# A change to a kernel

A Trainium2 kernel in raw Bass. Each change is traced through the code before it is run; then its result is given, and at the end why.

## The inputs

From the reference program:

~~~python
D_MODEL = 1024
BATCH = 1
SEQ = 256
DEPTH = 1
DEC_BATCH = 8
DEC_SEQ = 1
PAST_LEN = 2048
PAGE_SIZE = 128
D_CONV = D_MODEL
CONV_W = 3
N_RET_HEADS = 4
RET_DK = D_MODEL // N_RET_HEADS
RET_DV = 2 * RET_DK
RET_QK = N_RET_HEADS * RET_DK
RET_VDIM = N_RET_HEADS * RET_DV
RET_CHUNK = 128
ROPE_BASE = 10000.0
N_EXPERTS = 32
TOP_K = 4
D_FF = D_MODEL
SWIGLU_ALPHA = 1.702
SWIGLU_LIMIT = 7.0
EXPERT_BLOCK = 128
NORM_EPS = 1e-5
SPLIT_WIDTHS = (D_CONV, D_CONV, D_CONV, RET_QK, RET_QK, RET_VDIM, RET_VDIM, D_MODEL, D_MODEL)
N_IN_COLS = sum(SPLIT_WIDTHS)
kernel_name = "hybrid_conv_retention_moe_step"
_drawn_inputs = setup_inputs
def setup_inputs(seed: int = 0) -> dict:
    key = jax.random.key(seed)
    ks = jax.random.split(key, 20)
    f32 = jnp.float32
    nrm = lambda k, s, sc: jax.random.normal(k, s, f32) * sc
    return {
        "x_prompt": nrm(ks[0], (BATCH, SEQ, D_MODEL), 1.0),
        "x_sample": nrm(ks[1], (DEC_BATCH, DEC_SEQ, D_MODEL), 1.0),
        "state_conv": nrm(ks[2], (DEPTH, DEC_BATCH, CONV_W - 1, D_CONV), 0.5),
        "state_ret": nrm(ks[3], (DEPTH, DEC_BATCH, N_RET_HEADS, RET_DK, RET_DV), 0.1),
        "norm1": 1.0 + nrm(ks[4], (DEPTH, D_MODEL), 0.02),
        "w_in": nrm(ks[5], (DEPTH, D_MODEL, N_IN_COLS), D_MODEL ** -0.5),
        "conv_w": nrm(ks[6], (DEPTH, CONV_W, D_CONV), CONV_W ** -0.5),
        "w_a": nrm(ks[7], (DEPTH, D_CONV, D_MODEL), D_CONV ** -0.5),
        "w_b": nrm(ks[8], (DEPTH, RET_VDIM, D_MODEL), RET_VDIM ** -0.5),
        "w_o": nrm(ks[9], (DEPTH, D_MODEL, D_MODEL), D_MODEL ** -0.5),
        "norm2": 1.0 + nrm(ks[10], (DEPTH, D_MODEL), 0.02),
        "w_router": nrm(ks[11], (DEPTH, D_MODEL, N_EXPERTS), D_MODEL ** -0.5),
        "b_router": nrm(ks[12], (DEPTH, N_EXPERTS), 0.01),
        "w_e1": nrm(ks[13], (DEPTH, N_EXPERTS, D_MODEL, 2 * D_FF), D_MODEL ** -0.5),
        "b_e1": nrm(ks[14], (DEPTH, N_EXPERTS, 2 * D_FF), 0.02),
        "w_e2": nrm(ks[15], (DEPTH, N_EXPERTS, D_FF, D_MODEL), D_FF ** -0.5),
        "b_e2": nrm(ks[16], (DEPTH, N_EXPERTS, D_MODEL), 0.02),
        "norm_f": 1.0 + nrm(ks[17], (D_MODEL,), 0.02),
    }
def setup_inputs(seed=0):
    import zlib
    import numpy as np
    out = dict(_drawn_inputs(seed))
    spreads = {}
    factors = {'b_router': 2.813, 'b_e1': 5.501, 'b_e2': 6.277, 'norm_f': 2.87}
    for name, (base, spread) in spreads.items():
        noise = np.random.default_rng([zlib.crc32(name.encode()), seed]).standard_normal(out[name].shape)
        drawn = base * np.exp(spread * noise) if base else spread * noise
        out[name] = __import__('jax').numpy.asarray(drawn.astype(out[name].dtype))
    for name, factor in factors.items():
        out[name] = (out[name] * factor).astype(out[name].dtype)
    return out
~~~

## The kernel

This version passes the check below. Parts that the changes do not touch are left out, as marked.

~~~python
import concourse.bass as bass
from concourse import mybir
from contextlib import ExitStack
import numpy as np
F32 = mybir.dt.float32
BF16 = mybir.dt.bfloat16
I32 = mybir.dt.int32
ALU = mybir.AluOpType
ACT = mybir.ActivationFunctionType
AX = mybir.AxisListType
D = 1024
LP = 256
NS = 8
T = LP + NS
TT = 3
ROWS = (128, 128, NS)
KD = D // 128
H = 4
DK = D // H
DV = 2 * DK
NV = DV // 128
PAST = 2048
E = 32
TOP = 4
SLOTS = 64
PAIRS = E // 2
MAX_ROUNDS = -(-T // SLOTS)
# ... lines 28 to 34 left out
Y_BANKS = (4, 2)
ADD_TILES = ((0, 0), (0, 1), (1, 0), (1, 1))
TILE_ORDER = (2, 0, 1)
SPLITS = ((0, 2, 0, D), (0, 0, 0, D), (1, 2, 0, D), (1, 0, 0, D),
          (0, 1, 0, D // 2), (0, 1, D // 2, D), (1, 1, 0, D // 2), (1, 1, D // 2, D))
RANKED = 4096.0
RING = 12
CH = 2048
MIXER_CHUNKS = 5 * RING
W1_CHUNKS = 4
W2_CHUNKS = W1_CHUNKS // 2
# ... lines 46 to 53 stand in the diff
C_KDEC = C_TRI + 128
C_SLOT = C_KDEC + 2 * H
C_THR = C_SLOT + SLOTS
C_PICK = C_THR + MAX_ROUNDS
C_COS = C_PICK + E + 2
C_SIN, C_COSK, C_SINK = C_COS + T, C_COS + 2 * T, C_COS + 3 * T
C_MASK = C_COS + 4 * T
N_CONST = C_MASK + H * LP
# ... lines 62 to 87 left out
    for part in range(3):
        c[32 * part:32 * part + E, C_PICK:C_PICK + E + 2] = np.eye(E)[:, np.arange(E + 2) % E]
    return c
def mixer_parts():
# ... lines 92 to 104 left out
    yield from columns("w_in", 0, W_GA + 512, ("proj", ("ga", 1), 3))
    for n, w, c in (("wa", "w_a", 0), ("gb", "w_in", W_GB)):
        for g in range(2):
            yield from columns(w, 0, c + 512 * g, ("proj", (n, g), 3))
    for g in range(2):
        for half in range(2):
# ... lines 111 to 116 stand in the diff
    return np.ascontiguousarray(np.stack(parts)).reshape(MIXER_CHUNKS, 128, CH)
def laid_out_experts(inputs):
    w1 = np.asarray(inputs["w_e1"][0]).reshape(PAIRS, 2 * W1_CHUNKS, W1_KS, 128, 2 * D).transpose(0, 1, 3, 2, 4)
    w2 = np.asarray(inputs["w_e2"][0]).reshape(PAIRS, 2 * W2_CHUNKS, W2_FS, 128, D).transpose(0, 1, 3, 2, 4)
    out = np.empty((PAIRS, PAIR_CHUNKS, 128, WIDE), np.float32)
# ... lines 122 to 124 left out
def laid_out_tail(inputs):
    p = np.arange(128)
    same_row = (p[:, None] % 32 == p[None, :] % 32).astype(np.float32)
# ... lines 128 to 130 left out
DEFERRED = (2, 3)
# ... lines 132 to 134 left out
def mixer_order():
    main = []
    def proj(name, work=3.6):
# ... lines 138 to 153 left out
    order, due, held, summed, ends = [], [], [], [], []
    now, last, n = 0.0, 0.0, 0
    values_at = {}
    for event, work in main:
# ... lines 158 to 175 left out
        if n < H * NS and n // NS in values_at and now - values_at[n // NS] > VALUES_TO_STEP \
# ... lines 177 to 180 left out
            last = now
# ... lines 182 to 187 left out
    at = {e: i for i, e in enumerate(order)}
# ... lines 189 to 209 left out
        elif what in ("rsT", "kt"):
            use(event, TURN_BANK)
        elif what in ("sc", "ss"):
            use(event, SUM_BANK)
        elif what in ("out", "st"):
# ... lines 215 to 233 left out
def build(nc, a, o):
    order = mixer_order()
    plan, uses = bank_plan(order)
    ctx = ExitStack()
    with ctx:
        def sb(name, shape, dt=F32):
            return ctx.enter_context(nc.sbuf_tensor(name, shape, dt))
        def sem(name):
            return ctx.enter_context(nc.semaphore(name))
        ring = sb("ring", [128, RING, CH])
        hx = sb("hx", [128, TT, D])
        cst = sb("cst", [128, N_CONST])
# ... lines 246 to 254 left out
        arena = sb("arena", [128, 21700])
        def view(at, *dims):
            n = int(np.prod(dims))
            assert at + n <= 21700
            v = arena[:, at:at + n]
            if len(dims) == 2:
                v = v.rearrange("p (a b) -> p a b", a=dims[0])
            if len(dims) == 3:
                v = v.rearrange("p (a b c) -> p a b c", a=dims[0], b=dims[1])
            return v
# ... lines 265 to 285 left out
        S = [view(17480 + 1024 * n, 2, DV) for n in range(3)]
        vb = [view(20552 + 512 * n, DV) for n in range(2)]
# ... lines 288 to 290 left out
        aT = view(11880, KD, T)
        ctok = view(14000, D)
# ... lines 293 to 337 stand in the diff
        ident = cst[:, C_ID:C_ID + 128]
        tri = cst[:, C_TRI:C_TRI + 128]
        slot_no = cst[:, C_SLOT:C_SLOT + SLOTS]
        def mask(h, n):
            return cst[:, C_MASK + h * LP:C_MASK + h * LP + n]
        v_kept_dram = nc.dram_tensor("v_kept", (len(DEFERRED), 128, 2, DV), F32, kind="Internal").ap()
# ... lines 344 to 349 stand in the diff
        emptied = [sem(f"emptied{n}") for n in range(8)]
        x_in = [sem(f"x_in{t}") for t in range(TT)]
# ... lines 352 to 359 left out
        gate_sig, st_out = sem("gate_sig"), sem("st_out")
# ... lines 361 to 364 left out
        S_scaled, S_new, S_read = sem("S_scaled"), sem("S_new"), sem("S_read")
        rq_half, rq_ready, rq_used = sem("rq_half"), sem("rq_ready"), sem("rq_used")
# ... lines 367 to 372 stand in the diff
        part_ready, rest_ready, parts_zero = sem("part_ready"), sem("rest_ready"), sem("parts_zero")
        h_decode, xps_ready = sem("h_decode"), sem("xps_ready")
# ... lines 375 to 380 left out
        up_done, g_clip, u_clip, sig_ready, ug_ready, act_ready = (sem("up_done"), sem("g_clip"), sem("u_clip"),
# ... lines 382 to 385 left out
        hs_zero, hs_ready, tail_in, pad_zero = sem("hs_zero"), sem("hs_ready"), sem("tail_in"), sem("pad_zero")
# ... lines 387 to 407 left out
        def was_filled(eng, name):
            bank, n = plan[name]
            eng.wait_ge(filled[bank], n)
# ... lines 411 to 414 left out
        def _(sp):
            sp.dma_start(hx[0:NS, 2, :], a["x_sample"][:, 0, :]).then_inc(x_in[2], 16)
            for t in range(2):
                sp.dma_start(hx[:, t, :], a["x_prompt"][0, 128 * t:128 * (t + 1), :]).then_inc(x_in[t], 16)
            def load_tables(n):
                c = slice(TABLE_PARTS[n], TABLE_PARTS[n + 1])
                sp.dma_start(cst[:, c], a["tables"][:, c]).then_inc(cst_in[n], 16)
            load_tables(0)
            sp.dma_start(prow[R_STATE:R_STATE + 2 * NS, :], a["state_conv"][0].rearrange("b w d -> (b w) d")).then_inc(prow_in, 16)
            sp.dma_start(prow[R_CONV:R_CONV + 3, :], a["conv_w"][0]).then_inc(prow_in, 16)
            sp.dma_start(prow[R_NORM:R_NORM + 1, :], a["norm1"]).then_inc(prow_in, 16)
            sp.dma_start(prow[R_NORM2:R_NORM2 + 1, :], a["norm2"]).then_inc(prow_in, 16)
            mixer = [last for *_, last in mixer_parts()]
            assert len(mixer) == MIXER_CHUNKS
            def slot_free(n):
                was_filled(sp, mixer[n])
            for n in range(MIXER_CHUNKS):
                if n >= RING:
                    slot_free(n - RING)
                sp.dma_start(ring[:, n % RING, :], w_mixer[n]).then_inc(chunk[n % RING], 16)
                if n in (1, 3):
                    load_tables(1 + n // 2)
            def used(it, n):
                if n < 2 * W1_CHUNKS:
                    e, part = divmod(n, W1_CHUNKS)
                    if part == W1_CHUNKS - 1:
                        sp.wait_ge(up_done, 2 * it + (e + 1))
                    else:
                        sp.wait_ge(chunk_used, COUNTED * it + ((W1_CHUNKS - 1) * e + part + 1))
                else:
                    e, part = divmod(n - 2 * W1_CHUNKS, W2_CHUNKS)
                    if part == W2_CHUNKS - 1:
# ... lines 447 to 481 stand in the diff
            sp.wait_ge(y_scaled, 1)
            sp.dma_start(o["y_prompt"][0, 0:128, :], hx[:, 0, :]).then_inc(y_out, 16)
            sp.wait_ge(y_scaled, 2)
            sp.dma_start(o["y_prompt"][0, 128:256, 0:512], hx[:, 1, 0:512]).then_inc(y_out, 16)
            sp.wait_ge(y_out, 16 * 7)
        @block.gpsimd
        def _(pool):
# ... lines 489 to 497 left out
            src = a["state_ret"][0]
            total = H * NS
            def load(n):
# ... lines 501 to 504 left out
                pool.dma_start(S[n % 3], src[b, h].rearrange("(k p) v -> p k v", p=128)).then_inc(S_in[n % 3], 16)
            def load_v(n):
# ... lines 507 to 511 left out
                pool.dma_start(vb[n % 2], v_dram[h, b:b + 1, :].to_broadcast([128, DV])).then_inc(vb_in[n % 2], 16)
            pool.wait_ge(xn_ready, TT)
            pool.dma_start(router[:, :, :], a["w_router"][0].rearrange("(k p) e -> p k e", p=128)).then_inc(router_in, 16)
            pool.dma_start(router_b[:, :], a["b_router"].to_broadcast([128, E])).then_inc(router_in, 16)
# ... lines 516 to 520 left out
            for n in range(total):
# ... lines 522 to 525 left out
                if n + 2 < total:
                    load_v(n + 2)
                if 3 <= n + 2 < total:
# ... lines 529 to 541 stand in the diff
                pool.dma_start(v_kept[i], v_kept_dram[i]).then_inc(kept_in, 16)
                pool.dma_start(k_kept[i], k_kept_dram[i]).then_inc(kept_in, 16)
            pool.wait_ge(merged_ready, KD)
            pool.tensor_copy(pick[:, :, :], cst[:, C_PICK:C_PICK + 2].rearrange("p (e o) -> p e o", o=1)
                             .to_broadcast([128, 2, SLOTS])).then_inc(pick_ready, 1)
            pool.memset(xps[:, :], 0.0).then_inc(parts_zero, 1)
            def rest(i):
                part, t, lo, hi = SPLITS[i]
                n = ROWS[t]
                pool.wait_ge(part_ready, i + 1)
                is_part = xp[:, t, part, lo:hi] if t < 2 else sample_part[0:n, part, :]
                if part == 0:
                    src, dst = xn2[t][0:n, lo:hi], xn2[t][0:n, lo:hi]
                else:
                    src, dst = xn2[t][0:n, lo:hi], xp[:, t, 2, lo:hi] if t < 2 else sample_part[0:n, 2, :]
                    pool.wait_ge(rest_ready, SPLITS.index((0, t, lo, hi)) + 1)
# ... lines 558 to 565 stand in the diff
            pool.wait_ge(rounds_ready, 1)
            rounds = pool.value_load(rounds_i[0:1, 0:1], min_val=1, max_val=MAX_ROUNDS)
            pool.wait_ge(routed, 1)
            with pool.Fori(0, rounds) as r:
                with pool.Fori(0, PAIRS) as pair:
# ... lines 571 to 575 left out
                    pool.tensor_copy(pick[:, :, :],
                                     cst[:, bass.ds(e + C_PICK, 2)].rearrange("p (e o) -> p e o", o=1)
                                     .to_broadcast([128, 2, SLOTS])).then_inc(pick_ready, 1)
                pool.wait_ge(cols_ready, PAIRS * (r + 1))
                pool.tensor_tensor(rg[:, 0, :, :], rg[:, 0, :, :],
                                   cst[:, C_THR + 1:C_THR + 2].rearrange("p (a o) -> p a o", a=1).to_broadcast([128, TT, E + 2]),
# ... lines 582 to 587 stand in the diff
            for primed in (xg_lo,):
                ac.sem_inc(primed, PRIMED)
# ... lines 590 to 602 left out
            for event in order:
# ... lines 604 to 622 left out
                if what == "v":
                    t = which[1]
                    bank = read(ac, event)
                    if t < 2:
                        if t == 0 and h >= 1:
                            if h - 1 in DEFERRED:
                                was_filled(ac, ("out", h - 1, 1))
                                ac.wait_ge(saved, 32 * (DEFERRED.index(h - 1) + 1))
# ... lines 631 to 660 left out
                elif what == "st":
                    for g in range(2):
                        use = ("st", h, g)
                        bank = read(ac, use)
                        if g == 0 and h >= 1:
                            ac.wait_ge(st_out, 16 * h)
# ... lines 667 to 669 left out
                    ac.dma_start(o["ret_prompt"][0, 0, h].rearrange("(k p) v -> p k v", p=128), st[:, :, :]).then_inc(st_out, 16)
# ... lines 671 to 682 left out
                elif what == "ct":
                    bank = read(ac, event)
                    if h == 0:
                        ac.wait_ge(st_out, 16 * (H - len(DEFERRED)))
# ... lines 687 to 692 left out
                elif what == "proj":
# ... lines 694 to 704 left out
                    elif name in ("ga", "gb"):
                        bank = read(ac, event)
                        if name == "ga" and j == 0:
                            ac.wait_ge(rT_ready, H - 1 + g)
                        if (name, g, j) == ("gb", 0, 0):
                            was_filled(ac, ("proj", ("wa", 1), 3))
                        dst = (gas if name == "ga" else gbs)[:, 4 * g + j, :]
                        empties(ac.activation(dst, bank[:, 0:T], ACT.Sigmoid), event)
            def norm2(t):
                n = ROWS[t]
                ac.activation(squares2[t][0:n, :], hx[0:n, t, :], ACT.Square, accum_out=stat[0:n, t:t + 1]).then_inc(sumsq2, 1)
                ac.wait_ge(mean2, TILE_ORDER.index(t) + 1)
                ac.activation(stat[:, 6 + t:7 + t], stat[:, 3 + t:4 + t], ACT.Sqrt).then_inc(root2, 1)
            def split(part, t, lo=0, hi=D):
# ... lines 719 to 723 left out
                dst = xp[:, t, part, lo:hi] if t < 2 else sample_part[0:n, part, :]
                ac.activation(dst, xn2[t][0:n, lo:hi], ACT.Copy).then_inc(part_ready, 1)
# ... lines 726 to 744 left out
            for part in range(3):
                ac.activation(xps[32 * part:32 * part + NS, :], sample_part[0:NS, part, :], ACT.Copy).then_inc(xps_ready, 1)
            ac.wait_ge(hs_zero, 1)
            for j in range(4):
                ac.activation(hs[32 * j:32 * j + NS, :], hx[0:NS, 2, 256 * j:256 * (j + 1)], ACT.Copy).then_inc(hs_ready, 1)
            for c in range(2):
                was_read(ac, ("wo", 1, c))
            norm2(1)
            split(0, 1, 0, D // 2)
            split(0, 1, D // 2, D)
            def low_half(g):
                ac.wait_ge(gathered, 2 * g + (1 + PRIMED))
# ... lines 757 to 763 stand in the diff
            state_half(0, 1)
            state_out(0)
            low_half(0)
            ac.wait_ge(below_max, 1)
            ac.activation(route[:, 3:6, :], route[:, 3:6, :], ACT.Exp).then_inc(gate_exp, 1)
# ... lines 769 to 774 left out
            rounds = ac.value_load(rounds_i[0:1, 0:1], min_val=1, max_val=MAX_ROUNDS)
            with ac.Fori(0, rounds) as r:
                with ac.Fori(0, PAIRS) as pair:
                    it = r * PAIRS + pair
                    ac.wait_ge(pg_turned, it + (1 + PRIMED))
                    ac.wait_ge(pad_zero, 1)
# ... lines 781 to 787 stand in the diff
                        ac.wait_ge(act_turned, 2 * it + e + 1)
                        ac.activation(actT[:, e, :], psum[TURN_BANKS[e]][:, :], ACT.Copy).then_inc(actT_ready, 1)
                    for e in range(2):
                        ac.wait_ge(down_done, 2 * it + e + 1)
                        ac.activation(ysb[SLOTS * e:SLOTS * (e + 1), 512:1024], psum[Y_BANKS[e]][64:128, :], ACT.Copy)\
                            .then_inc(y_hi_ready, 1)
            ac.activation(stat[:, 13:14], stat[:, 12:13], ACT.Sqrt)
            ac.wait_ge(added, ADDS * PAIRS * rounds + 1)
            ac.activation(squares3[:, 4, 0:256], hs[:, :], ACT.Square, accum_out=stat[:, 4:5]).then_inc(hs_squared, 1)
            for n, (t, c) in enumerate(ADD_TILES):
                ac.wait_ge(added, ADDS * PAIRS * rounds + (n + 2))
# ... lines 799 to 808 left out
                if n == 1:
                    ac.wait_ge(hs_summed, 1)
                    ac.activation(stat[:, 7:8], psum[3][:, 0:1], ACT.Sqrt, scale=1.0 / D, bias=stat[:, 15:16]).then_inc(hs_root, 1)
            ac.wait_ge(inv3, 2)
            ac.wait_ge(gained, 1)
            ac.activation(y_gained, y_gained, ACT.Copy, scale=stat[:, 11:12]).then_inc(y_last, 1)
# ... lines 815 to 821 stand in the diff
            for primed in (P_ready, xg_hi):
                v.sem_inc(primed, PRIMED)
# ... lines 824 to 828 left out
                v.wait_ge(dve, steps[0])
            def prepare_experts():
# ... lines 831 to 837 stand in the diff
                    own(v.memset(parts[3 * E:128, :], 0.0))
                    src = bias[0:E, :]
                    for part in range(3):
                        own(v.tensor_copy(bias_part[0:E, 0:n], src))
# ... lines 842 to 846 left out
                        src = bias_rest[0:E, 0:n]
                v.sem_inc(prepared, 1)
            def mean_to(src, dst, out_sem):
                v.tensor_scalar(dst, src, 1.0 / D, EPS, ALU.mult, ALU.add).then_inc(out_sem, 1)
# ... lines 851 to 869 left out
            v.tensor_copy(xsT[:, :, 0:NS], xnT[:, :, LP:T]).then_inc(xsT_ready, 1)
# ... lines 871 to 873 left out
            def rotate(event):
                _, (name, g), j = event
                dst, cs, sn = (qT, cos, sin) if name == "q" else (kT, cosk, sink)
# ... lines 877 to 885 left out
                v.tensor_tensor(dst[:, j - 1, :], rot[:, 0, :], rot[:, 1, :], ALU.subtract).then_inc(qk_ready, 1)
                v.tensor_tensor(dst[:, j, :], rot[:, 2, :], rot[:, 3, :], ALU.add).then_inc(qk_ready, 1)
# ... lines 888 to 1024 left out
            def logits(t):
# ... lines 1026 to 1045 left out
            for t in TILE_ORDER:
# ... lines 1047 to 1055 left out
                            turned(1, 0)
                else:
# ... lines 1058 to 1064 stand in the diff
                    own(logits(2))
                    empties(logits(0), "logits")
                    was_read(v, "logits")
# ... lines 1068 to 1074 left out
                    empties(v.tensor_tensor(hx[:, 1, 512:1024], hx[:, 1, 512:1024], bank[:, :], ALU.add), ("wo", 1, 1))
# ... lines 1076 to 1100 left out
            hot(P[:, 0:2, :], 0).then_inc(first_hot, 1)
            hot(P32, 1).then_inc(first_hot, 1)
# ... lines 1103 to 1109 left out
            hot(P[:, 4:6, :], 2).then_inc(P_ready, 1)
# ... lines 1111 to 1119 left out
            def high_half(g):
                v.wait_ge(gathered, 2 * g + (2 + PRIMED))
                v.tensor_copy(xgT[:, 4:8, :], psum[7][:, :].rearrange("p (k s) -> p k s", k=4)).then_inc(xg_hi, 1)
# ... lines 1123 to 1144 left out
            rounds = v.value_load(rounds_i[0:1, 0:1], min_val=1, max_val=MAX_ROUNDS)
            slots = slot_no.rearrange("p (o s) -> p o s", o=1).to_broadcast([128, 2 * TT, SLOTS])
            def per_slot(n):
                return rgc[:, n, :, :].rearrange("p t (e o) -> p (t e) o", o=1).to_broadcast([128, 2 * TT, SLOTS])
            def one_hots(g, it):
                v.wait_ge(cols_ready, g)
                v.wait_ge(gathered, 2 * g + PRIMED)
                v.tensor_tensor(P, slots, per_slot(0), ALU.is_equal).then_inc(P_ready, 1)
                v.wait_ge(P_ready, 2 * g + (1 + PRIMED))
                v.wait_ge(pg_turned, it + PRIMED)
                v.tensor_tensor(Pg, P, per_slot(1), ALU.mult).then_inc(P_ready, 1)
            def add_results(n):
                v.wait_ge(combined, ADDS * n + 1)
                v.tensor_tensor(hs[:, :], hs[:, :], psum[ADD_BANKS[0]][:, 0:256], ALU.add).then_inc(added, 1)
                for i, (t, c) in enumerate(ADD_TILES):
                    v.wait_ge(combined, ADDS * n + (i + 2))
                    v.tensor_tensor(hx[:, t, 512 * c:512 * (c + 1)], hx[:, t, 512 * c:512 * (c + 1)],
                                    psum[ADD_BANKS[i + 1]][:, :], ALU.add).then_inc(added, 1)
                v.wait_ge(added, ADDS * n + 2 * ADDS)
            def activate(it, e):
                v.wait_ge(up_done, 2 * it + (e + 1))
                v.tensor_scalar(gcl[:, e, :], psum[2 * e][:, :], LIMIT, None, ALU.min).then_inc(g_clip, 1)
                v.tensor_scalar(ucl[:, e, :], psum[2 * e + 1][:, :], LIMIT, -LIMIT, ALU.min, ALU.max).then_inc(u_clip, 1)
                v.wait_ge(g_clip, 2 * it + e + 1)
                v.wait_ge(u_clip, 2 * it + e + 1)
                v.scalar_tensor_tensor(ucl[:, e, :], ucl[:, e, :], 1.0, gcl[:, e, :], ALU.add, ALU.mult).then_inc(ug_ready, 1)
                v.wait_ge(ug_ready, 2 * it + e + 1)
                v.wait_ge(sig_ready, 2 * it + e + 1)
# ... lines 1173 to 1179 stand in the diff
                activate(it, 1)
                high_half(it + 1)
                for e in range(2):
                    v.wait_ge(down_done, 2 * it + e + 1)
                    v.tensor_copy(ysb[SLOTS * e:SLOTS * (e + 1), 0:512], psum[Y_BANKS[e]][0:64, :]).then_inc(y_ready, 1)
            with v.Fori(0, rounds) as r:
                expert_pair(r, 0, first=True)
                v.wait_ge(hs_ready, 4)
# ... lines 1188 to 1194 stand in the diff
            v.scalar_tensor_tensor(hs[:, :], hs[:, :], stat[:, 14:15], nfs, ALU.mult, ALU.mult).then_inc(hs_out, 1)
            for t, n in ((0, D), (1, D // 2)):
# ... lines 1197 to 1202 left out
        def _(pe):
            at = [0]
            for primed in (pg_turned, gathered, pick_read):
                pe.sem_inc(primed, PRIMED)
            def chunk_ready(n):
                pe.wait_ge(chunk[n % RING], 16 * (n // RING + 1))
            def weight(n, k):
                return ring[:, n % RING, 512 * k:512 * (k + 1)]
            first = {}
# ... lines 1212 to 1245 left out
            for event in order:
                what, *which = event
                if what == "proj":
# ... lines 1249 to 1252 left out
                    if (name, j) == (("wb", 0), 0):
                        pe.wait_ge(rT_ready, H)
# ... lines 1255 to 1378 left out
            def final_states(first, last):
                pe.wait_ge(kept_in, 32 * len(DEFERRED))
# ... lines 1381 to 1423 left out
            for b in (6, 7):
                pe.wait_ge(emptied[b], uses[b])
            pe.wait_ge(rest_ready, 4)
            pe.wait_ge(first_hot, 1)
            for half in range(2):
# ... lines 1429 to 1438 left out
                if half == 0:
                    pe.wait_ge(P_ready, 1 + PRIMED)
                    pe.wait_ge(xps_ready, 3)
                for k, out in outs:
                    ins = pe.matmul(out, xps[:, 128 * k:128 * (k + 1)], P[:, 4:6, :], start=False, stop=k % 4 == 3)
                ins.then_inc(gathered, 1)
# ... lines 1445 to 1451 stand in the diff
                pe.wait_ge(P_ready, 2 * g + (1 + PRIMED))
                pe.wait_ge(xg_lo, g + PRIMED)
                pe.wait_ge(xg_hi, g + PRIMED)
                for half in range(2):
                    for k in range(4 * half, 4 * half + 4):
# ... lines 1457 to 1463 left out
            def combine(n):
                pe.wait_ge(y_ready, 2 * n + 2)
                pe.wait_ge(y_hi_ready, 2 * n + 2)
                for j in range(4):
                    ins = pe.matmul(psum[ADD_BANKS[0]][32 * j:32 * (j + 1), 0:256], pgT[:, LP:LP + 32],
                                    ysb[:, 256 * j:256 * (j + 1)], start=True, stop=True)
                ins.then_inc(combined, 1)
# ... lines 1471 to 1486 stand in the diff
                            pe.wait_ge(xg_hi if k else xg_lo, g + (1 + PRIMED))
                        n = W1_CHUNKS * e + k // W1_KS
# ... lines 1489 to 1497 stand in the diff
                                    ins = pe.matmul(out, xgT[:, k, 64 * e:64 * (e + 1)],
                                                    held(n, 2 * D * (k % W1_KS) + c), start=False, stop=k == KD - 1)
                        if k >= 0 and k % W1_KS == W1_KS - 1:
                            ins.then_inc(up_done if k == KD - 1 else chunk_used, 1)
# ... lines 1502 to 1513 left out
                if first:
                    pe.wait_ge(kept_read, 2 * len(DEFERRED))
# ... lines 1516 to 1520 left out
                if first:
                    pe.wait_ge(emptied[2], uses[2])
# ... lines 1523 to 1527 left out
                for e in range(2):
                    pe.wait_ge(act_ready, 2 * it + e + 1)
                    for k in range(4):
# ... lines 1531 to 1539 stand in the diff
                    for f in range(KD):
                        n = 2 * W1_CHUNKS + W2_CHUNKS * e + f // W2_FS
                        if last and n == PAIR_CHUNKS - 1 and f < KD - 1:
                            pe.wait_ge(piece[f % W2_FS], 16 * r + 16)
# ... lines 1544 to 1564 stand in the diff
OUTPUTS = [("y_prompt", (1, LP, D)), ("y_sample", (NS, 1, D)), ("conv_prompt", (1, 1, 2, D)),
           ("ret_prompt", (1, 1, H, DK, DV)), ("conv_sample", (1, NS, 2, D)), ("ret_sample", (1, NS, H, DK, DV))]
# ... lines 1567 to 1580 left out
~~~

## The check

Each version is built for the chip and then run in the instruction-level simulator with its race detector on. The run must end, and the outputs must be finite and agree with the reference within bounds. A version can fail by a data race, a semaphore race, a deadlock, NaN or inf, wrong values, a read of memory that it has not written, or a refusal by the build. The simulator fills memory that was never written with NaN and refuses most reads of bytes that still belong to an earlier tile.

## Change 1, to the kernel above

~~~diff
--- before.py
+++ after.py
@@ -46,8 +46,11 @@
 W1_KS, W2_FS = KD // W1_CHUNKS, KD // W2_CHUNKS
 PAIR_CHUNKS = 2 * (W1_CHUNKS + W2_CHUNKS)
 WIDE = W1_KS * 2 * D
-WIDE_SLOTS = RING * CH // WIDE
-SLOT_CHUNKS = RING // WIDE_SLOTS
+SLOT_CHUNKS = WIDE // CH
+RING_SLOTS = RING // SLOT_CHUNKS
+WIDE_SLOTS = RING_SLOTS + 2
+USES = 2 * PAIR_CHUNKS // WIDE_SLOTS
+FIRST_ORDER = (0, 1, 2, 3, 6, 4, 5, 7, 8, 9, 10, 11)
 COUNTED = PAIR_CHUNKS - 4
 C_ID = 0
 C_TRI = C_ID + 128
@@ -111,6 +114,10 @@
             yield from columns("w_b", D * half, 512 * g, ("proj", ("wb", g), 3))
     for g in range(2):
         yield from columns("w_o", 0, 512 * g, ("wo", 1, g))
+def slot_of(half, n):
+    return (PAIR_CHUNKS * half + n) % WIDE_SLOTS
+def filling(two, half, n):
+    return USES * two + (PAIR_CHUNKS * half + n) // WIDE_SLOTS + 1
 def laid_out_mixer(inputs):
     parts = [inputs[name][0, row:row + 512, c:c + 512].reshape(4, 128, 512).transpose(1, 0, 2)
              for name, row, c, _ in mixer_parts()]
@@ -293,45 +300,45 @@
         merged = view(6592, KD, T)
         gas = merged
         gbs = view(8704, KD, T)
-        xn2 = [view(0, D), cst[:, C_COS:C_COS + D], view(2048, D)]
-        hT = view(3072, KD, T)
-        ws = view(5184, D)
-        route = view(5184, 20, E)
-        squares2 = [view(9240, D), view(9240 + 3 * D // 2, D), view(18172, D)]
-        xp = view(9240, 3 * 2 * D // 2).bitcast(BF16).rearrange("p (t n d) -> p t n d", n=3, t=2)
-        v_kept = [view(12824, 2, DV), view(17148, 2, DV)]
-        k_kept = [view(13848, 2, DK), view(14360, 2, DK)]
-        st_kept = [view(3072, 2, DV), view(4096, 2, DV)]
-        xps = view(12312, D // 2).bitcast(BF16)
-        P = view(8336, TT * 2 * SLOTS // 2).bitcast(BF16).rearrange("p (t s) -> p t s", s=SLOTS)
-        Pg = view(8528, TT * 2, SLOTS)
-        pick = view(8912, SLOTS).bitcast(BF16).rearrange("p (e s) -> p e s", e=2)
+        xn2 = [view(0, D), cst[:, C_COS:C_COS + D], view(1024, D)]
+        hT = view(8704, KD, T)
+        ws = view(0, D)
+        route = view(19168, 20, E)
+        squares2 = [view(10816, D), view(10816 + 3 * D // 2, D), view(18144, D)]
+        xp = view(10816, 3 * 2 * D // 2).bitcast(BF16).rearrange("p (t n d) -> p t n d", n=3, t=2)
+        v_kept = [view(15072, 2, DV), view(16096, 2, DV)]
+        k_kept = [view(17120, 2, DK), view(17632, 2, DK)]
+        st_kept = [view(1024, 2, DV), view(18144, 2, DV)]
+        xps = view(13888, D // 2).bitcast(BF16)
+        P = view(2048, TT * 2 * SLOTS // 2).bitcast(BF16).rearrange("p (t s) -> p t s", s=SLOTS)
+        Pg = view(14400, TT * 2, SLOTS)
+        pick = view(2240, SLOTS).bitcast(BF16).rearrange("p (e s) -> p e s", e=2)
         xgT = view(0, KD, 128)
         gcl = view(1024, 2, 512)
-        ucl = view(2048, 2, 512)
-        sig = view(3072, 2, 512)
-        acts = view(4096, 2, 512)
-        squares3 = view(1024, 5, D // 2)
-        y_gained = view(17148, D // 2)
-        actT = view(5120, 2, 512)
-        ysb = view(6144, D)
-        pgT = view(21244, LP + 32)
-        same_row = view(7456, 128)
-        nfs = view(7584, D // 4)
-        n2b = view(15100, D)
-        nfb = view(16124, D)
+        ucl = view(15072, 2, 512)
+        sig = view(16096, 2, 512)
+        acts = ucl
+        squares3 = view(10816, 5, D // 2)
+        y_gained = view(16096, D // 2)
+        actT = view(17120, 2, 512)
+        ysb = view(18144, D)
+        pgT = view(21344, LP + 32)
+        n2b = cst[:, C_COS + D:C_COS + 2 * D]
         b2 = view(17148, D)
         b1 = view(18172, 2 * D)
-        bp = view(20220, D).bitcast(BF16)
-        P32 = view(21532, 2, SLOTS)
-        bp2 = view(19708, D // 2).bitcast(BF16)
+        bp = view(20320, D).bitcast(BF16)
+        P32 = view(6464, 2, SLOTS)
+        bp2 = view(19808, D // 2).bitcast(BF16)
         bias_rest = view(10816, 2 * D)
         bias_part = view(12864, D).bitcast(BF16)
+        slots = [ring[:, SLOT_CHUNKS * n:SLOT_CHUNKS * (n + 1), :].rearrange("p a n -> p (a n)") for n in range(RING_SLOTS)]
+        slots += [view(2368, WIDE), view(6592, WIDE)]
+        same_row, nfs, nfb = slots[0][:, 0:128], slots[0][:, 128:384], slots[0][:, 384:384 + D]
         tri_b = sb("tri_b", [128, 128], BF16)
         ones_b = sb("ones_b", [128, 128], BF16)
         sel_b = sb("sel_b", [128, TT, E], BF16)
         rs_t = sb("rs_t", [128, 128])
-        sample_part = view(18172, 3 * D // 2).bitcast(BF16).rearrange("p (n d) -> p n d", n=3)
+        sample_part = view(10816 + 3 * D // 2, 3 * D // 2).bitcast(BF16).rearrange("p (n d) -> p n d", n=3)
         psum = [ctx.enter_context(nc.psum_tensor(f"bank{n}", [128, 512], F32)) for n in range(8)]
         cos, sin = cst[:, C_COS:C_COS + T], cst[:, C_SIN:C_SIN + T]
         cosk, sink = cst[:, C_COSK:C_COSK + T], cst[:, C_SINK:C_SINK + T]
@@ -344,6 +351,8 @@
         k_kept_dram = nc.dram_tensor("k_kept", (len(DEFERRED), 128, 2, DK), F32, kind="Internal").ap()
         v_dram = nc.dram_tensor("v_decode", (H, NS, DV), F32, kind="Internal").ap()
         chunk = [sem(f"chunk{n}") for n in range(RING)]
+        slot_in = [chunk[SLOT_CHUNKS * n] for n in range(RING_SLOTS)] + [sem("rT_slot_in"), sem("merged_slot_in")]
+        slot_base = [MIXER_CHUNKS // RING] * RING_SLOTS + [0, 0]
         chunk_used = sem("chunk_used")
         piece = [sem(f"piece{n}") for n in range(W2_FS - 1)]
         filled = [sem(f"filled{n}") for n in range(8)]
@@ -367,6 +376,7 @@
         sq_ready, sq_half, sq_sum = sem("sq_ready"), sem("sq_half"), sem("sq_sum")
         rT_ready, ctok_out, merged_ready = sem("rT_ready"), sem("ctok_out"), sem("merged_ready")
         saved, kept_in, kept_read = sem("saved"), sem("kept_in"), sem("kept_read")
+        kept_out = [sem(f"kept_out{n}") for n in range(len(DEFERRED))]
         prepared = sem("prepared")
         late_in = sem("late_in")
         sumsq2, mean2, root2 = sem("sumsq2"), sem("mean2"), sem("root2")
@@ -447,35 +457,46 @@
                         sp.wait_ge(down_done, 2 * it + (e + 1))
                     else:
                         sp.wait_ge(chunk_used, COUNTED * it + (2 * (W1_CHUNKS - 1) + (W2_CHUNKS - 1) * e + part + 1))
-            def load_pair(it, pair, first=False, last=False):
-                for n in range(PAIR_CHUNKS):
-                    at = SLOT_CHUNKS * (n % WIDE_SLOTS)
-                    dst = ring[:, at:at + SLOT_CHUNKS, :].rearrange("p a n -> p (a n)")
+            def load_pair(it, pair, half, first=False, last=False):
+                for n in FIRST_ORDER if first else range(PAIR_CHUNKS):
+                    at = slot_of(half, n)
+                    dst = slots[at]
                     src = w_pairs[bass.ds(pair, 1), n].rearrange("o p n -> p (o n)")
                     if n >= WIDE_SLOTS:
                         used(it, n - WIDE_SLOTS)
-                    elif first:
+                    elif not first:
+                        used(it - 1, n + PAIR_CHUNKS - WIDE_SLOTS)
+                    elif n < RING_SLOTS:
                         for part in range(SLOT_CHUNKS):
-                            slot_free(MIXER_CHUNKS - RING + at + part)
+                            slot_free(MIXER_CHUNKS - RING + SLOT_CHUNKS * at + part)
+                    elif n == RING_SLOTS:
+                        was_filled(sp, ("proj", ("wb", 1), 3))
                     else:
-                        used(it - 1, n + PAIR_CHUNKS - WIDE_SLOTS)
+                        was_filled(sp, ("wo", 1, 1))
+                        was_filled(sp, "logits")
+                        was_filled(sp, "last_logits")
                     if last and n == PAIR_CHUNKS - 1:
                         for f in range(W2_FS):
                             sp.dma_start(dst[:, D * f:D * (f + 1)], src[:, D * f:D * (f + 1)])\
-                                .then_inc(piece[f] if f < W2_FS - 1 else chunk[at], 16)
+                                .then_inc(piece[f] if f < W2_FS - 1 else slot_in[at], 16)
                     else:
-                        sp.dma_start(dst, src).then_inc(chunk[at], 16)
-            load_pair(0, 0, first=True)
-            with sp.Fori(1, PAIRS - 1) as pair:
-                load_pair(pair, pair)
-            load_pair(PAIRS - 1, PAIRS - 1, last=True)
+                        sp.dma_start(dst, src).then_inc(slot_in[at], 16)
+            def load_rest(r):
+                with sp.Fori(0, PAIRS // 2 - 1) as two:
+                    load_pair(r * PAIRS + two * 2 + 1, two * 2 + 1, 1)
+                    load_pair(r * PAIRS + two * 2 + 2, two * 2 + 2, 0)
+                load_pair(r * PAIRS + (PAIRS - 1), PAIRS - 1, 1, last=True)
+            load_pair(0, 0, 0, first=True)
+            load_rest(0)
             sp.wait_ge(rounds_ready, 1)
             rounds = sp.value_load(rounds_i[0:1, 0:1], min_val=1, max_val=MAX_ROUNDS)
             with sp.If(rounds > 1):
                 with sp.Fori(1, rounds) as r:
-                    with sp.Fori(0, PAIRS - 1) as pair:
-                        load_pair(r * PAIRS + pair, pair)
-                    load_pair(r * PAIRS + (PAIRS - 1), PAIRS - 1, last=True)
+                    load_pair(r * PAIRS, 0, 0)
+                    load_rest(r)
+            sp.wait_ge(up_done, 2 * PAIRS * rounds)
+            sp.dma_start(slots[0][:, 0:384], a["tail"]).then_inc(tail_in, 16)
+            sp.dma_start(nfb, a["norm_f"].rearrange("(o n) -> o n", o=1).to_broadcast([128, D])).then_inc(tail_in, 16)
             sp.wait_ge(hs_out, 1)
             for j in range(4):
                 sp.dma_start(o["y_sample"][:, 0, 256 * j:256 * (j + 1)], hs[32 * j:32 * j + NS, :]).then_inc(y_out, 16)
@@ -529,13 +550,12 @@
                     load(n + 2)
             for n in range(3):
                 pool.wait_ge(S_out[n], 16 * len(range(n, total, 3)))
-            pool.memset(pgT[:, T:LP + 32], 0.0).then_inc(pad_zero, 1)
             pool.wait_ge(rT_ready, H)
             was_filled(pool, ("ss", H - 1))
+            pool.memset(pgT[:, T:LP + 32], 0.0).then_inc(pad_zero, 1)
             pool.dma_start(b1[0:E, :], a["b_e1"][0]).then_inc(late_in, 16)
             pool.dma_start(b2[0:E, :], a["b_e2"][0]).then_inc(late_in, 16)
             pool.dma_start(n2b[:, :], a["norm2"][0:1, :].to_broadcast([128, D])).then_inc(late_in, 16)
-            pool.dma_start(nfb[:, :], a["norm_f"].rearrange("(o n) -> o n", o=1).to_broadcast([128, D])).then_inc(late_in, 16)
             pool.wait_ge(prepared, 1)
             pool.wait_ge(saved, 32 * len(DEFERRED))
             for i in range(len(DEFERRED)):
@@ -558,8 +578,6 @@
                 pool.tensor_tensor(dst, src, is_part, ALU.subtract).then_inc(rest_ready, 1)
             for i in range(4):
                 rest(i)
-            was_filled(pool, ("wo", 1, 1))
-            pool.dma_start(arena[:, 7456:7456 + 384], a["tail"]).then_inc(tail_in, 16)
             pool.wait_ge(gathered, 2 + PRIMED)
             for i in range(4, len(SPLITS)):
                 rest(i)
@@ -582,6 +600,7 @@
                                    ALU.subtract).then_inc(round_done, 1)
                 pool.wait_ge(round_done, r + 1)
             pool.wait_ge(added, ADDS * PAIRS * rounds + ADDS)
+            pool.wait_ge(tail_in, 32)
             pool.tensor_tensor(y_gained, hx[:, 1, 512:D], nfb[:, 512:D], ALU.mult).then_inc(gained, 1)
         @block.scalar
         def _(ac):
@@ -757,7 +776,7 @@
                 ac.activation(xgT[:, 0:4, :], psum[6][:, :].rearrange("p (k s) -> p k s", k=4), ACT.Copy).then_inc(xg_lo, 1)
             def state_out(i):
                 ac.wait_ge(kept_read, 2 * (i + 1))
-                ac.dma_start(o["ret_prompt"][0, 0, DEFERRED[i]].rearrange("(k p) v -> p k v", p=128), st_kept[i]).then_inc(st_out, 16)
+                ac.dma_start(o["ret_prompt"][0, 0, DEFERRED[i]].rearrange("(k p) v -> p k v", p=128), st_kept[i]).then_inc(kept_out[i], 16)
             def state_half(i, g):
                 ac.activation(st_kept[i][:, g, :], read(ac, ("st", DEFERRED[i], g))[:, :], ACT.Copy).then_inc(kept_read, 1)
             state_half(0, 0)
@@ -781,7 +800,7 @@
                     ac.activation(pgT[:, 0:T], psum[TURN_BANKS[0]][:, 0:T], ACT.Copy).then_inc(pgT_ready, 1)
                     for e in range(2):
                         ac.wait_ge(g_clip, 2 * it + e + 1)
-                        ac.wait_ge(st_out, 16 * H)
+                        ac.wait_ge(kept_out[1], 16)
                         ac.activation(sig[:, e, :], gcl[:, e, :], ACT.Sigmoid, scale=ALPHA).then_inc(sig_ready, 1)
                     low_half(it + 1)
                     for e in range(2):
@@ -815,7 +834,9 @@
             ac.wait_ge(y_last, 1)
             ac.dma_start(o["y_prompt"][0, 128:256, 512:D], y_gained).then_inc(y_out, 16)
             ac.wait_ge(row0_out, 16)
-            ac.wait_ge(st_out, 16 * H)
+            ac.wait_ge(st_out, 16 * (H - len(DEFERRED)))
+            for out in kept_out:
+                ac.wait_ge(out, 16)
         @block.vector
         def _(v):
             steps = [0]
@@ -831,7 +852,7 @@
                 v.wait_ge(router_in, 32)
                 v.tensor_tensor(router[:, :, :], router[:, :, :], par[:, :, R_NORM2:R_NORM2 + 1].to_broadcast([128, KD, E]),
                                 ALU.mult).then_inc(router_ready, 1)
-                v.wait_ge(late_in, 64)
+                v.wait_ge(late_in, 48)
                 was_filled(v, ("proj", ("wa", 1), 3))
                 v.wait_ge(ctok_out, 32)
                 for bias, parts, n in ((b1, bp, 2 * D), (b2, bp2, D)):
@@ -1058,7 +1079,7 @@
                     was_read(v, ("wo", 2, 0))
                     v.tensor_tensor(hx[0:n, t, :], hx[0:n, t, :], ws[0:n, :], ALU.add).then_inc(h_decode, 1)
                     v.wait_ge(h_decode, 1)
-                    v.wait_ge(late_in, 64)
+                    v.wait_ge(late_in, 48)
                     own(v.memset(route[:, :, :], 0.0))
                 if t == 1:
                     read(v, "logits")
@@ -1173,7 +1194,9 @@
                 v.tensor_tensor(acts[:, e, :], ucl[:, e, :], sig[:, e, :], ALU.mult).then_inc(act_ready, 1)
             def expert_pair(r, pair, first=False):
                 it = r * PAIRS + pair
-                if not first:
+                if first:
+                    v.wait_ge(kept_out[0], 16)
+                else:
                     add_results(it - 1)
                 activate(it, 0)
                 one_hots(it + 1, it + 1)
@@ -1188,7 +1211,7 @@
                 with v.Fori(1, PAIRS) as pair:
                     expert_pair(r, pair)
                 add_results(r * PAIRS + (PAIRS - 1))
-            v.wait_ge(tail_in, 16)
+            v.wait_ge(tail_in, 32)
             v.wait_ge(hs_root, 1)
             v.reciprocal(stat[:, 14:15], stat[:, 7:8]).then_inc(hs_inv, 1)
             v.wait_ge(hs_inv, 1)
@@ -1445,7 +1468,6 @@
             rounds_at = rounds_i[0:1, 0:1]
             pe.wait_ge(rounds_ready, 1)
             rounds = pe.value_load(rounds_at, min_val=1, max_val=MAX_ROUNDS)
-            uses_before = MIXER_CHUNKS // RING
             pe.wait_ge(kept_read, 2)
             pe.wait_ge(emptied[1], uses[1])
             def gather(g):
@@ -1471,16 +1493,15 @@
                 for i, (t, c) in enumerate(ADD_TILES):
                     pe.matmul(psum[ADD_BANKS[i + 1]][:, :], pgT[:, 128 * t:128 * (t + 1)], ysb[:, 512 * c:512 * (c + 1)],
                               start=True, stop=True).then_inc(combined, 1)
-            def expert_pair(r, pair, first=False, last=False):
+            def expert_pair(r, pair, two, half, first=False, last=False):
                 it = r * PAIRS + pair
                 g = it
+                two = r * (PAIRS // 2) + two
                 def slot_ready(n):
-                    uses = PAIR_CHUNKS // WIDE_SLOTS
-                    pe.wait_ge(chunk[SLOT_CHUNKS * (n % WIDE_SLOTS)],
-                               16 * uses * it + 16 * (uses_before + n // WIDE_SLOTS + 1))
+                    at = slot_of(half, n)
+                    pe.wait_ge(slot_in[at], 16 * filling(two, half, n) + 16 * slot_base[at])
                 def held(n, at):
-                    at += SLOT_CHUNKS * CH * (n % WIDE_SLOTS)
-                    return ring[:, at // CH, at % CH:at % CH + 512]
+                    return slots[slot_of(half, n)][:, at:at + 512]
                 def first_layer(e, ks):
                     for k in ks:
                         if e == 0 and k in (0, 4):
@@ -1489,9 +1510,9 @@
                         if k >= 0 and k % W1_KS == 0:
                             slot_ready(n)
                         for q in range(2):
-                            for half in range(2):
-                                out = psum[2 * e + q][64 * half:64 * (half + 1), :]
-                                c = D * q + 512 * half
+                            for side in range(2):
+                                out = psum[2 * e + q][64 * side:64 * (side + 1), :]
+                                c = D * q + 512 * side
                                 if k < 0:
                                     pe.matmul(out, pick[:, e, :], bp[:, c:c + 512], start=True, stop=False)
                                 else:
@@ -1531,9 +1552,9 @@
                         ins = pe.transpose(psum[TURN_BANKS[e]][:, 128 * k:128 * (k + 1)], acts[:, e, 128 * k:128 * (k + 1)], ident)
                     ins.then_inc(act_turned, 1)
                 for e in range(2):
-                    for half in range(2):
-                        ins = pe.matmul(psum[Y_BANKS[e]][64 * half:64 * (half + 1), :], pick[:, e, :],
-                                        bp2[:, 512 * half:512 * (half + 1)], start=True, stop=False)
+                    for side in range(2):
+                        ins = pe.matmul(psum[Y_BANKS[e]][64 * side:64 * (side + 1), :], pick[:, e, :],
+                                        bp2[:, 512 * side:512 * (side + 1)], start=True, stop=False)
                     if e == 1:
                         ins.then_inc(pick_read, 1)
                     pe.wait_ge(actT_ready, 2 * it + (e + 1))
@@ -1544,21 +1565,22 @@
                         elif f % W2_FS == 0 or last and f == KD - 1:
                             slot_ready(n)
                         lhs = actT[:, e, 128 * (f % 4) + 64 * (f // 4):128 * (f % 4) + 64 * (f // 4) + 64]
-                        for half in range(2):
-                            ins = pe.matmul(psum[Y_BANKS[e]][64 * half:64 * (half + 1), :], lhs,
-                                            held(n, D * (f % W2_FS) + 512 * half), start=False, stop=f == KD - 1)
+                        for side in range(2):
+                            ins = pe.matmul(psum[Y_BANKS[e]][64 * side:64 * (side + 1), :], lhs,
+                                            held(n, D * (f % W2_FS) + 512 * side), start=False, stop=f == KD - 1)
                         if f % W2_FS == W2_FS - 1:
                             ins.then_inc(down_done if f == KD - 1 else chunk_used, 1)
             with pe.Fori(0, rounds) as r:
-                expert_pair(r, 0, first=True)
-                with pe.Fori(1, PAIRS - 1) as pair:
-                    expert_pair(r, pair)
-                expert_pair(r, PAIRS - 1, last=True)
+                expert_pair(r, 0, 0, 0, first=True)
+                with pe.Fori(0, PAIRS // 2 - 1) as two:
+                    expert_pair(r, two * 2 + 1, two, 1)
+                    expert_pair(r, two * 2 + 2, two + 1, 0)
+                expert_pair(r, PAIRS - 1, PAIRS // 2 - 1, 1, last=True)
                 pe.wait_ge(xg_lo, PAIRS * r + (PAIRS + 1 + PRIMED))
                 pe.wait_ge(xg_hi, PAIRS * r + (PAIRS + 1 + PRIMED))
                 combine(r * PAIRS + (PAIRS - 1))
             pe.wait_ge(hs_squared, 1)
-            pe.wait_ge(tail_in, 16)
+            pe.wait_ge(tail_in, 32)
             pe.matmul(psum[3][:, 0:1], same_row, stat[:, 4:5], start=True, stop=True).then_inc(hs_summed, 1)
 INPUTS = ["x_prompt", "x_sample", "state_conv", "state_ret", "norm1", "conv_w", "norm2",
           "w_router", "b_router", "b_e1", "b_e2", "norm_f"]
~~~

### Trace

1. Hunks in order.
   - Constants: SLOT_CHUNKS 4096/2048 = 2, RING_SLOTS 6, WIDE_SLOTS 8, USES 24/8 = 3. FIRST_ORDER and two helpers are new.
   - Arena: most late views move. Slots 6 and 7 are arena views at 2368 and 6592. n2b goes into cst; same_row, nfs and nfb go into slot 0; acts becomes ucl.
   - Semaphores: slot_in, slot_base, two new slot semaphores, kept_out[0..1].
   - SP: load_pair by half, loop unrolled by two, tail and nfb loaded at the end.
   - Pool: pad memset later, nfb and tail loads gone, wait on tail_in 32.
   - ACT: state_out increments kept_out[i]; sig waits kept_out[1].
   - DVE: late_in 48, a kept_out[0] wait, tail_in 32.
   - PE: slot_ready and held by slot_of; loop unrolled by two.

2. Slot rotation. Half 0 puts n 0..7 in slots 0..7 and n 8..11 in 0..3. Half 1 puts n 0..3 in 4..7 and n 4..11 in 0..7. filling for two=0 gives half 0: 1 (n<8), 2 (n 8..11); half 1: 2 (n<4), 3 (n≥4). Two=1 starts at 4. Each slot gets exactly 3 fills per two pairs, and 8 twos per round gives 24, matched by `two = r * (PAIRS // 2) + two`. PE calls `expert_pair(r, two * 2 + 2, two + 1, 0)`, so pair 2 is two=1, half 0, filling 4: correct. The last pair is 15, two=7, half 1: filling 23 for n<4 and 24 after it.

3. Semaphore values. Ring slot at uses chunk[2*at], which holds 16*5 = 80 from the mixer, and slot_base is 5. PE waits 80+16 on the first fill. Arena slots start at 0. Can two fills of one slot be in flight together? The next fill waits for the use of the load 8 places earlier: `used(it, n - WIDE_SLOTS)` for n 8..11 names 0..3, and `used(it - 1, n + 4)` names 4..11 of the pair before. COUNTED = 8 = 6 W1 + 2 W2 counted chunks, so `chunk_used` values agree. PE waited for the earlier fill before that use, so no ambiguous wait appears. The last chunk, n=11 at slot 7, adds only its fourth piece to slot_in[7]; the other three have piece semaphores.

4. First loads and deadlock. Mixer chunks 48..55 are wb and 56..59 are wo. n 0..3 wait for wb chunks, n=6 for ("wb",1),3, n=4,5 for wo, n=7 for wo(1,1) and both logits. None of these needs an expert weight, and PE consumes 0..3 first. n 8..11 wait on pair 0's own chunks 0..3, already loaded. SP makes progress. Whether "last_logits" is a name in the plan stands in left-out lines.

5. Slot 6, 2368..6464. The size of rT is 16*264 = 4224 floats, ending at 6592 where merged begins if it starts at 2368; its view line is left out. The old hT, ws and xn2[2] left this range. P is 2048..2240, pick 2240..2304, P32 6464..6592: none overlaps. wb's last fill is PE's last read of rT.

6. Slot 7, 6592..10688. It covers merged (to 8704) and most of hT (8704..10816). Merged is last read by wo(1,1), hT by the logits matmuls; all three waits are printed. hT over gbs: hT comes from the wo results, which need merged, which consumed gbs. xp starts at 10816, past the slot.

7. sample_part at 12352..13888 is exactly xp[:,1] and covers squares2[1]. Could tile 1 overwrite the sample parts early? The ACT code copies `sample_part` into xps in three activations and only afterwards calls `norm2(1)` and `split(0, 1, ...)`. Pool's rest for tile 1 needs part_ready from those splits. ACT is strict FIFO, so its own reads precede the overwriting Square. The third part is written by Pool's rest(2); ACT's wait for it lies in left-out lines, and that dependency predates the change.

8. Kept states. v_kept 15072..17120, k_kept 17120..18144, st_kept[0] 1024..2048, st_kept[1] 18144..19168. k_kept overlaps b2 (17148..18172), but Pool waits `prepared`, after which DVE has read b1 and b2. `prepared` also follows ctok_out 32, which covers xps (13888..14400) over ctok (14000..).
   gcl shares st_kept[0]: DVE has `v.wait_ge(kept_out[0], 16)` before activate. sig shares v_kept[1], and actT shares k_kept: ACT waits kept_out[1] first. ucl shares v_kept[0]: PE waited kept_read 2 before its gather, and up_done follows. ysb shares st_kept[1]: down_done descends from sig, after kept_out[1].
   st_kept[0] over xn2[2]: ACT writes it after the xps copies, which need Pool's rest of the sample.

9. acts = ucl. The product is written exactly over its input after `ug_ready`, so each element is read before its write. The next pair's clip waits for up_done 2*(it+1)+e+1; PE's matmuls complete in order, so pair it's transposes of acts are finished.

10. n2b occupies C_COS+1024..2048 of C_COS+2080: 32 sink columns and most of the mask. Pool's load follows `rT_ready` H and the last ss fill. Rotated k and masked scores of every head feed rT, so those reads precede it. late_in now has three DMAs, 48; both printed waits ask for 48.

11. route 19168..19808 overlaps b1 (to 20220), but its memset follows late_in and, on DVE, appears after the bias work; where prepare_experts is called is left out. bp2 19808..20320, bp 20320..21344 and pgT 21344..21632 abut without overlap, below 21700. The pad memset at 21608..21632 follows rT_ready; an earlier owner of 21576..21700 is not printed.

12. Tail. SP waits up_done 2*PAIRS*rounds. Slot 0's last content is n=4 of pair 15, a W1 chunk, so PE has read it. Two DMAs give tail_in 32, and Pool, DVE and PE all wait 32. y_gained over sig follows all `added`. squares3 over xp: the final combine follows xg_lo and xg_hi for the last gather, and ACT waits `added`.

13. Names. PE renames its inner `half` to `side`, so slot_of receives the argument. DVE's local `slots` does not disturb the outer list. held's widest read is 2048+1024+512 to 4096, inside the slot. st_out ends at 2 DMAs, 32, plus one on each kept_out.

14. Weighing. No printed line yields a fault. The riskiest new access is slot 7's load over merged and hT, closed by `was_filled(sp, "last_logits")` with the wo and logits waits. Remaining doubt lies in hidden arena owners. The forecast is a pass.

Verdict before the run: it passes the check (chance of passing: 80 in 100).

### Result

The version failed with a data race.

~~~text
RaceCondition: Single-core race (core 0)
WRITE(arena) without proper synchronization with prior op READ(arena) which is Activation instruction #195, but this WRITE is only synchronized with Activation instructions through #193.
Prior Instruction I-1596 : ACT Activation wait:S[part_ready]>=3 out=[dt.bfloat16@arena_set+27776:[[43400, 8], [1, 1024]]] in=[dt.bfloat16@arena_set+24704:[[43400, 8], [1, 1024]], 0, 1, 0] func=ActivationFunctionType.Copy  update:S[xps_ready]++1
Current Instruction I-1606 : ACT Activation wait:S[emptied3]>=6 out=[dt.float32@arena_set+12352:[[21700, 128], [1, 1024]], dt.float32@stat_set+1:[[16, 128], [1, 1]]] in=[dt.float32@hx_set+1024:[[3072, 128], [1, 1024]], 0, 1, 0] func=ActivationFunctionType.Square  update:S[sumsq2]++1
~~~

## Trying a fix

The prior op reads bf16 offset 24704, float column 12352 of `arena`, on 8 partitions, and writes offset 27776, column 13888, and increments `xps_ready`: the `part` 0 copy of `sample_part` into `xps`. The current op is the Square of `norm2(1)`, writing 1024 floats from 12352, which is `squares2[1]`. It waits on `emptied3`, which does not cover Activation #195. Change 1 moved `sample_part` to `view(10816 + 3 * D // 2, ...)`, that same column. Step 7 met this overlap but took ACT's queue order for completion. Square covers parts 0 and 1, and the tile 1 rest later writes over part 2. The repair can wait for all three copies before `norm2(1)`. One wait there keeps the new layout and also covers the later `xp[:, 1]` writes.

~~~diff
--- before.py
+++ after.py
@@ -769,4 +769,5 @@
             for c in range(2):
                 was_read(ac, ("wo", 1, c))
+            ac.wait_ge(xps_ready, 3)
             norm2(1)
             split(0, 1, 0, D // 2)
~~~

Each of the three copies increments `xps_ready` once, so 3 is reached exactly when all reads of `sample_part` are complete, and nothing increments it afterwards. The copies stand ahead of the wait on the same queue, so it adds no cycle. Pool's tile 1 work follows later `part_ready` increments and is covered too. The remaining risk is a second race in the many moved views, whose earlier owners stand partly in left-out lines. Chance of passing: 77 in 100.

The patched version passed the check.

The run confirms that waiting for all three `xps` copies clears the reported race and that no other failure follows in this check; the patched version was not run on a chip. The patch cures the fault by ordering completion. The Square touches parts 0 and 1 only. Change 1 stays whole; ACT gives up running ahead of those copies' completion at this point. A count of 3 shows that ACT's three copies are complete. Pool's `rest` for tile 2 also reads parts 0 and 1 through `is_part`, and what orders the Square after those reads stands in left-out lines; the check reported no race there.

## Why change 1 failed

The rule, shown by the message for two ACT instructions, is that an overwrite must be covered by a completion wait or an explicit drain even against a read on the same engine. Before the change no wait was needed here: `sample_part` stood at 18172 and `squares2[1]` at 10776, so they were disjoint.

On a chip harm is unlikely. The Trainium skill's ScalarE page measures about 93 ns of overlap between back-to-back ACTIVATEs, each costing at least 186 ns, and its PSUM page calls the queue strict FIFO. Four `hs` copies lie between. So the added wait mainly satisfies the checker; this was not run on a chip.

The trace in hindsight. Step 7 had the right buffers and addresses and asked the right question, then closed it with "ACT is strict FIFO, so its own reads precede the overwriting Square". It also assumed that the race detector accepts queue order. That was never tested against the code, which carries same-engine waits: DVE increments `g_clip` and then waits on it before using `gcl`, and `add_results` ends with a wait on `added`, which DVE itself increments. Between the third `xps` copy and `norm2(1)`, the printed ACT lines of the failing version wait on `hs_zero` and on `was_read` for `wo`, and never on `xps_ready`. The only printed wait on it was PE's; the patched version adds ACT's.

Step 14 therefore named slot 7 as the riskiest access instead of this overlay.

To carry over. When a change overlays one buffer on another, look for a semaphore wait that covers completion of the last reads before the new write, even where reader and writer share an engine: this race detector does not accept ACT's program order alone.
